# A change to a kernel

A Trainium2 kernel in Tile. Each change is traced through the code before it is run; then its result is given, and at the end why.

## The inputs

From the reference program:

~~~python
D_MODEL = 1024
BATCH = 1
SEQ = 512
DEPTH = 2
DEC_BATCH = 1
DEC_SEQ = 256
PAST_LEN = 128
N_EVEN = (DEPTH + 1) // 2
N_ODD = DEPTH // 2
HY_WIDTH = D_MODEL // 2
HY_SHORT = 3
HY_EMB = 33
HY_BANDS = (HY_EMB - 1) // 2
HY_FILT = 64
HY_INNER = 2
HY_MAX_DECAY = math.log(1e-2) / 0.3
HY_MIN_DECAY = math.log(1e-2) / 1.5
MLA_HEADS = 8
MLA_NOPE = 64
MLA_ROPE = 32
MLA_V = 64
MLA_Q_RANK = 384
MLA_KV_RANK = 256
ROPE_THETA = 10000.0
Q_BLOCK = 128
EVEN_IN = 3 * HY_WIDTH + MLA_Q_RANK + MLA_KV_RANK + MLA_ROPE
EVEN_MIX = HY_WIDTH + MLA_HEADS * MLA_V
CF_WIDTH = D_MODEL // 2
CF_KERNEL = 31
POOL_WIDTH = D_MODEL // 2
POOL_WINDOWS = (2, 4, 8, 16)
POOL_GROUP = POOL_WIDTH // len(POOL_WINDOWS)
ODD_IN = 2 * CF_WIDTH + POOL_WIDTH
ODD_MIX = CF_WIDTH + POOL_WIDTH
D_FF = 4 * D_MODEL
DN_ALPHA = (2 * DEPTH) ** 0.25
DN_BETA = (8 * DEPTH) ** -0.25
LN_EPS = 1e-5
RMS_EPS = 1e-6
kernel_name = 'hyena_mla_conformer_pool_deepnorm_encoder'
_first_inputs = setup_inputs
~~~

The reference program's inputs, by name, type and shape:

~~~text
x_prompt: float32 [1, 512, 1024]
x_sample: float32 [1, 256, 1024]
ev_w_in: float32 [1, 1024, 2208]
hy_conv_w: float32 [1, 3, 1536]
hy_conv_b: float32 [1, 1536]
hy_filt_w1: float32 [1, 33, 64]
hy_filt_b1: float32 [1, 64]
hy_filt_w_inner: float32 [1, 2, 64, 64]
hy_filt_b_inner: float32 [1, 2, 64]
hy_filt_freq: float32 [1, 64]
hy_filt_w_out: float32 [1, 64, 1024]
hy_skip: float32 [1, 512]
mla_q_norm: float32 [1, 384]
mla_w_uq: float32 [1, 384, 768]
mla_kv_norm: float32 [1, 256]
mla_w_ukv: float32 [1, 256, 1024]
ev_w_out: float32 [1, 1024, 1024]
od_w_in: float32 [1, 1024, 1536]
od_b_in: float32 [1, 1536]
cf_dw_w: float32 [1, 31, 512]
cf_dw_b: float32 [1, 512]
cf_ln_g: float32 [1, 512]
cf_ln_b: float32 [1, 512]
pool_w: float32 [1, 4, 128, 128]
pool_scale: float32 [1, 512]
od_w_out: float32 [1, 1024, 1024]
od_b_out: float32 [1, 1024]
ln1_g: float32 [2, 1024]
ln1_b: float32 [2, 1024]
mlp_w1: float32 [2, 1024, 4096]
mlp_w2: float32 [2, 4096, 1024]
ln2_g: float32 [2, 1024]
ln2_b: float32 [2, 1024]
~~~

## The kernel

This version passes the check below. Parts that the changes do not touch are left out, as marked.

~~~python
import math
from contextlib import ExitStack
import numpy as np
import concourse.bass as bass
import concourse.tile as tile
from concourse import mybir
from concourse.masks import make_identity
F32 = mybir.dt.float32
F32R = mybir.dt.float32r
AF = mybir.ActivationFunctionType
ALU = mybir.AluOpType
AX = mybir.AxisListType
P = 128
D = 1024
KD = D // P
LP, LS = 512, 256
T = LP + LS
NT = T // P
SEQS = ((0, LP), (LP, LS))
# ... lines 20 to 23 left out
QSCALE = float(96 ** -0.5)
CK = 31
PADC = CK // 2
WINS = (2, 4, 8, 16)
TWO_PI = 2.0 * math.pi
RC1 = 6.28125
# ... lines 30 to 37 stand in the diff
    return w.reshape(k // P, P, m // P, P).transpose(2, 1, 0, 3)
def _moving_units(w):
    k, n = w.shape
# ... lines 41 to 44 left out
def _constants():
    f = np.float32
    out = {}
    feats = np.zeros((P, T), f)
    decay = np.zeros((8, P, 512), f)
    dl = np.abs(np.linspace(math.log(1e-2) / 1.5, math.log(1e-2) / 0.3, 512)).astype(f)
    bands = np.linspace(1e-4, 15, 16).astype(f)[None, :]
    n = 0
    for s, (off, L) in enumerate(SEQS):
# ... lines 54 to 67 left out
        nj = h // P
        fw, inv = [], []
# ... lines 70 to 80 left out
    tab = np.ones((3, P, T), f)
    for off, L in SEQS:
# ... lines 83 to 89 left out
    sel = np.zeros((P, P), f)
# ... lines 91 to 93 left out
    rc = np.zeros((4, T), f)
    for g, w in enumerate(WINS):
        for off, L in SEQS:
            pos = np.arange(L)
            st, en = np.clip(pos - w // 2, 0, L), np.clip(pos + w // 2, 0, L)
# ... lines 99 to 101 left out
def _layout(i):
# ... lines 103 to 109 left out
    kr = w[:, 2176:]
    kr = np.concatenate([kr, kr[:, 16:], kr[:, :16], np.zeros((D, 64), w.dtype)], 1)
# ... lines 112 to 133 left out
    pad = lambda a: np.concatenate([a, np.zeros((a.shape[0], P - a.shape[1]), a.dtype)], 1)
    cols = [
        np.concatenate([_cols(g["hy_conv_w"][0][j]) for j in range(3)], 1),
# ... lines 137 to 149 stand in the diff
    for l in range(2):
        rows += [g["ln1_g"][l], g["ln1_b"][l], g["ln2_g"][l], g["ln2_b"][l]]
    out["rows"] = np.stack(rows + [g["od_b_out"][0]])
    out["skip"] = g["hy_skip"]
    fw = np.zeros((P, 3, P), out["cols"].dtype)
    fw[:33, 0, :64] = g["hy_filt_w1"][0]
# ... lines 156 to 158 left out
    fo = np.zeros((P, 1024), out["cols"].dtype)
# ... lines 160 to 162 left out
class _Encoder:
    def __init__(self, tc, d, outs):
        self.tc, self.nc, self.d, self.outs = tc, tc.nc, d, outs
        self.n = self.nw = 0
        self.nraw = {}
    def pool(self, name, bufs=1, side=None, space=None, reuse="tile"):
        kw = {}
        if side:
# ... lines 171 to 177 stand in the diff
        self.n += 1
# ... lines 179 to 185 stand in the diff
        elif eng == "pool":
            self.nc.gpsimd.tensor_copy(dst, src)
        else:
            self.nc.vector.tensor_copy(dst, src)
    def lo(self, dst, src, hi, eng="dve"):
        e = self.nc.vector if eng == "dve" else self.nc.gpsimd
        e.tensor_tensor(out=dst, in0=src, in1=hi.bitcast(F32), op=ALU.subtract)
    def split(self, h, l, src, he="act", le="dve"):
        self.hi(h, src, he)
        self.lo(l, src, h, le)
# ... lines 196 to 200 left out
    def weights(self, src, n=1024):
        with self.tc.high_priority():
            pool = self.ring()
            raw = self.raw(pool)
            self.nc.sync.dma_start(raw[:, :n], src)
            h = self.t(pool, [P, 1024], "wh", F32R)
            l = self.t(pool, [P, 1024], "wl", F32R)
            self.split(h[:, :n], l[:, :n], raw[:, :n])
        return h, l
    def mm3(self, out, a, b, start, stop):
        mm = self.nc.tensor.matmul
        mm(out, a[0], b[0], start=start, stop=False)
# ... lines 213 to 219 stand in the diff
            xs = [q[:, k % 4, off : off + n] for q in x[k // 4]]
            self.mm3(out, (wh[:, k], wl[:, k]), xs, k == 0, k == KD - 1)
    def quads(self, pool, tag="quad"):
        return [
            tuple(self.t(pool, [P, 4, T], tag, F32R) for _ in range(2)) for _ in range(2)
# ... lines 225 to 249 stand in the diff
                with self.pool("l2") as lp:
                    x = self.out_proj("w_oo", mix, (2, 3, 0, 1), xp2, 4, lp)
                xs.close()
                self.mlp(1, x, 6, None)
            tail.close()
    def setup(self):
# ... lines 256 to 272 stand in the diff
            self.nc.sync.dma_start(v, self.d["rows"][r + j : r + j + 1, :].to_broadcast([P, D]))
        return rows
    def newton(self, out, var, tmp, eng):
        nc = self.nc
        eng.tensor_tensor(out=tmp, in0=out, in1=out, op=ALU.mult)
        nc.vector.tensor_tensor(out=tmp, in0=tmp, in1=var, op=ALU.mult)
# ... lines 279 to 287 left out
    def stats(self, t, pool):
        nc = self.nc
        st = self.t(pool, [P, 2, 6], "st", bufs=2)
# ... lines 291 to 295 left out
    def layer_norm(self, t, rows, pool, xq):
        nc = self.nc
        acc, mv = self.acc[t], self.stats(t, pool)
        nb = mv[:, 3:4]
        nc.vector.tensor_scalar(out=nb, in0=mv[:, 0:1], scalar1=mv[:, 2:3], scalar2=-1.0, op0=ALU.mult, op1=ALU.mult)
        for h, eng in enumerate((nc.gpsimd, nc.vector)):
            sl = slice(h * 512, h * 512 + 512)
# ... lines 303 to 310 left out
        for h in (1, 0):
            ps = self.bank("a")
            for j in range(4):
                k = 4 * h + j
# ... lines 315 to 326 stand in the diff
                    for j in range(2):
                        k = 2 * kp + j
                        a = [q[:, k % 4, t * P : t * P + P] for q in mix[k // 4]]
                        b = [w[:, j * 512 : j * 512 + 512] for w in ws[kp]]
                        self.mm3(ps, a, b, i + j == 0, i == len(kps) - 1 and j == 1)
                av = self.acc[t][:, c * 512 : c * 512 + 512]
                nc.vector.scalar_tensor_tensor(out=av, in0=av, scalar=ALPHA, in1=ps, op0=ALU.mult, op1=ALU.add)
                if c == 1:
                    self.layer_norm(t, rows, lp, xq)
        return xq
    def mlp(self, l, x, row, xp):
        nc = self.nc
        w1, w2 = self.d[f"w1_{l}"], self.d[f"w2_{l}"]
        with self.pool("ml") as mp:
            rows = self.ln_rows(mp, row)
            xq = None
            hid = {}
            def up(ms):
                rs, wus = {}, {}
# ... lines 346 to 353 left out
                for m in ms:
                    h = self.t(mp, [P, T], "hh", F32R, bufs=8)
                    lo = self.t(mp, [P, T], "hl", F32R, bufs=8)
                    sq = self.t(mp, [P, T], "sq", bufs=2)
# ... lines 358 to 372 left out
            for e in range(9):
# ... lines 374 to 384 left out
                else:
                    if xp:
                        xq = self.quads(xp)
                    ws = [[self.weights(w2[c, 2 * e + j]) for j in range(2)] for c in range(2)]
                    for t in range(NT):
                        for c in range(2):
                            down_unit(e, c, t, ws[c])
                        self.layer_norm(t, rows, mp, xq)
            return xq
# ... lines 394 to 414 stand in the diff
        for k in range(KD):
            st = self.buf(eb)
            self.nc.sync.dma_start(st, self.d["xT"][k, :, :LP])
            self.split(x[k // 4][0][:, k % 4, :LP], x[k // 4][1][:, k % 4, :LP], st)
        for k in range(0, KD, 2):
            st = self.buf(eb).rearrange("p (k t) -> p k t", k=2)
            self.nc.sync.dma_start(st, self.d["xT"][k : k + 2, :, LP:].rearrange("k p t -> p k t"))
            h, l = (q[:, k % 4 : k % 4 + 2, LP:] for q in x[k // 4])
            self.split(h, l, st)
# ... lines 424 to 442 stand in the diff
            nc.vector.tensor_scalar(out=n, in0=n, scalar1=RMAGIC, scalar2=None, op0=ALU.subtract)
# ... lines 444 to 455 stand in the diff
        n = nj * L // 2
        m = [self.t(pool, [P, 2, n], f"m{s}{e}{q}", F32R) for q in "hl"]
        for f in range(2):
            raw = self.tmp(sp)[:, :n]
            self.nc.sync.dma_start(raw, self.d[f"mat{s}"][:, src, f * n : f * n + n])
            self.split(m[0][:, f], m[1][:, f], raw, "act", "pool")
# ... lines 462 to 480 stand in the diff
                    dec2 = dec
                    if e == 0 and j == 0:
                        dec2 = self.tmp(sp)
                        nc.sync.dma_start(dec2, d["decay"][6 + s])
# ... lines 485 to 491 stand in the diff
                    for name, op, dst in (("s", ALU.add, hs), ("d", ALU.subtract, hd)):
# ... lines 493 to 499 stand in the diff
                    yield
            self.mats[s] = [self.matrix(gp, s, e, e, sp) for e in range(2)]
            yield
            self.G.append([])
            for kt in range(nj):
                self.G[s].append(self.freq(s, kt, hs, hd, lambda q: self.gt[s][kt][q], sp))
                yield
    def freq(self, s, kt, c_in, s_in, out, sp):
        nc = self.nc
        nj = SEQS[s][1] // 256
        r = []
        for f, src in ((0, c_in), (1, s_in)):
            pss = []
            for e in range(2):
                ps = self.bank("b")
                mh, ml = self.mats[s][e]
                for j in range(nj):
                    a = [m[:, f, j, kt * P : kt * P + P] for m in (mh, ml)]
                    self.mm3(ps, a, src[e, j], j == 0, j == nj - 1)
                pss.append(ps)
            odd = self.tmp(sp)
            nc.scalar.activation(odd, pss[1], AF.Copy)
            lo_, mi_ = out(2 * f), out(2 * f + 1)
            nc.vector.tensor_tensor(out=lo_, in0=pss[0], in1=odd, op=ALU.add)
            if f == 0:
                nc.vector.tensor_tensor(out=mi_, in0=pss[0], in1=odd, op=ALU.subtract)
            else:
# ... lines 527 to 545 stand in the diff
                nc.vector.tensor_scalar(
                    out=var[:, off : off + n], in0=ps[:, :n], scalar1=1.0 / (cnt * P), scalar2=RMS_EPS,
                    op0=ALU.mult, op1=ALU.add,
                )
            nc.scalar.activation(rs, var, AF.Ln)
            nc.scalar.activation(rs, rs, AF.Exp, scale=-0.5)
            self.newton(rs, var, self.t(sp, [P, T], "fa", bufs=2), nc.gpsimd)
            for i in range(cnt):
# ... lines 554 to 622 stand in the diff
                nc.gpsimd.tensor_tensor(out=zc, in0=zc, in1=conv[s][2], op=ALU.mult)
                z[c].append(zc)
        for _ in side:
            pass
        self.zT = []
        for s, (off, L) in enumerate(SEQS):
            zt = {}
            for e in range(2):
                for j in range(L // 256):
                    ps = self.bank("b")
                    for c in range(4):
                        src = z[c][s].rearrange("p (t e) -> p e t", e=2)[:, e, j * P : j * P + P]
                        nc.tensor.transpose(ps[:, c * P : c * P + P], src, self.ident)
                    zh, zl = (self.buf(eb, F32R) for _ in range(2))
# ... lines 637 to 662 stand in the diff
                    p1 = self.tmp(sp)
                    p2 = self.tmp(sp)
                    tt(V, p1, a, g, ALU.mult)
                    tt(G_, p2, b, q, ALU.mult)
                    tt(V, p1, p1, p2, ALU.subtract)
# ... lines 668 to 672 left out
                outs = []
                for o, a, b, op in (
                    (t1, ya, yb, ALU.add), (t2, wa, wb, ALU.subtract),
                    (gr, ya, yb, ALU.subtract), (gm, wa, wb, ALU.add),
                ):
                    tt(V, o, a, b, op)
# ... lines 679 to 692 stand in the diff
                x0 = self.x0[c][:, off : off + L].rearrange("p (t e) -> p e t", e=2)
                V.tensor_tensor(out=x0, in0=x0, in1=ps[:, :L].rearrange("p (e t) -> p e t", e=2), op=ALU.mult)
                src = self.x0[c][:, off : off + L]
# ... lines 696 to 729 stand in the diff
            if o == 0:
                w[p] = self.weights(d["w_qk"][p])
                wk = [v[:, 768:].rearrange("p (k m) -> p k m", k=2) for v in w[p]]
                for off, n in SEQS:
                    ps = self.bank("a")
                    for k in range(2):
                        self.mm3(
                            ps[:, :n], [v[:, k] for v in wk], [c[:, 3 + k, off : off + n] for c in cn], k == 0, k == 1
                        )
                    for kk, (a, b) in zip(K[p % 2], ((0, 64), (64, 128))):
                        self.split(kk[0][a:b, off : off + n], kk[1][a:b, off : off + n], ps[a:b, :n])
            wq = [v[:, :768].rearrange("p (h k m) -> p h k m", h=2, k=3) for v in w[p]]
            qf = self.t(ap, [P, T], "qf", bufs=1)
            q = [self.t(ap, [P, T], f"q{i}", F32R, bufs=2) for i in range(2)]
            for off, n in SEQS:
                ps = self.bank("a")
                for k in range(3):
                    self.mm3(
                        ps[:, :n], [v[:, o, k] for v in wq], [c[:, k, off : off + n] for c in cn], k == 0, k == 2
                    )
                nc.vector.tensor_tensor(
                    out=qf[:, off : off + n], in0=ps[:, :n], in1=tab[o][:, off : off + n], op=ALU.mult
                )
            self.split(q[0], q[1], qf, "act", "pool")
# ... lines 754 to 765 stand in the diff
                in1=mx.unsqueeze(2).to_broadcast([P, NT, P]),
                op=ALU.mult,
# ... lines 768 to 773 stand in the diff
            if hd < 7:
                nxt = prep(hd + 1)
            if o == 0:
                op = self.t(ap, [P, T], "op", bufs=1)
                rs = self.t(ap, [P, T], "rs", bufs=1)
# ... lines 779 to 801 stand in the diff
        nc.scalar.activation(rs[a : a + 64, off : off + L], po[b : b + 64, :L], AF.Copy)
        nc.scalar.activation(op[a : a + 64, off : off + L], po[a : a + 64, :L], AF.Copy)
# ... lines 804 to 809 stand in the diff
                df.append(self.pool_in(op, x, j))
            mix = self.quads(xp)
            for j in range(4):
                self.pool_out(op, df[j], j, mix[1])
            for c in range(2):
                bo = self.t(op, [P, 512], "nv", bufs=4)
                sl = slice(c * 512, c * 512 + 512)
# ... lines 817 to 822 left out
    def conformer_tile(self, op, x, j):
        nc, d = self.nc, self.d
        W = T + 3 * PADC
# ... lines 826 to 830 left out
        for off, n in SEQS:
# ... lines 832 to 836 left out
        for i, (off, n) in enumerate(SEQS):
# ... lines 838 to 862 left out
    def conformer_norm(self, op, co, mix):
        nc = self.nc
        for i, (off, L) in enumerate(SEQS):
            nq = L // P
            nt = []
            for t in range(nq):
                ps = self.bank("a")
                c0 = off + PADC * i + t * P
                for j in range(4):
                    nc.tensor.transpose(ps[:, j * P : j * P + P], co[j][:, c0 : c0 + P], self.ident)
                st = self.t(op, [P, 6], "st", bufs=2)
# ... lines 874 to 886 left out
    def pool_in(self, op, x, g):
        nc, d = self.nc, self.d
        PD = 8
        W = T + 3 * PD
# ... lines 891 to 893 left out
        wu = self.weights(d["w_oi"][8 + g])
        for i, (off, n) in enumerate(SEQS):
# ... lines 896 to 899 left out
        rc = self.t(op, [P, T], "rcn", bufs=1)
        nc.sync.dma_start(rc, d["rcount"][g : g + 1, :].to_broadcast([P, T]))
        cur, lo, hi = u, 0, W
        sh = [(1, 0), (1, 1), (2, 2), (4, 4)]
# ... lines 904 to 912 left out
        for i, (off, n) in enumerate(SEQS):
# ... lines 914 to 924 left out
        dh = self.t(op, [P, T], "dh", F32R, bufs=1)
        dl = self.t(op, [P, T], "dl", F32R, bufs=1)
        self.split(dh, dl, df)
        for off, n in SEQS:
# ... lines 929 to 945 left out
    outs = []
# ... lines 947 to 953 left out
~~~

## The check

Each version is built for the chip and then run in the instruction-level simulator with its race detector on. The run must end, and the outputs must be finite and agree with the reference within bounds. A version can fail by a data race, a semaphore race, a deadlock, NaN or inf, wrong values, a read of memory that it has not written, or a refusal by the build. The simulator fills memory that was never written with NaN and refuses most reads of bytes that still belong to an earlier tile. Tile gives a tile its slot at its first write; tiles of one tag take their slots in the order in which the code first writes them, while other ready work may be reordered; a deadlock over slots is found when the kernel is built.

## Change 1, to the kernel above

~~~diff
--- before.py
+++ after.py
@@ -30,8 +30,8 @@
 RC2 = float(np.float32(TWO_PI - RC1))
 RMAGIC = 12582912.0
 GRP = ((0, 384), (384, 384))
-C_CW, C_CB, C_QN, C_KN, C_BI = 0, 36, 48, 51, 53
-C_DW, C_DB, C_CG, C_CBB, C_PS, C_FI = 65, 189, 193, 197, 201, 205
+C_CW, C_CB, C_QN, C_KN, C_FI = 0, 36, 48, 51, 53
+C_BI, C_DW, C_DB, C_CG, C_CBB, C_PS = 57, 69, 193, 197, 201, 205
 NCOL = 209
 def _feature_units(w):
     k, m = w.shape
@@ -137,13 +137,13 @@
         _cols(g["hy_conv_b"][0]),
         _cols(g["mla_q_norm"][0]),
         _cols(g["mla_kv_norm"][0]),
+        pad(np.stack([g["hy_filt_b1"][0], *g["hy_filt_b_inner"][0], g["hy_filt_freq"][0]])).T,
         _cols(g["od_b_in"][0])[:, order],
         g["cf_dw_w"][0].T.reshape(4, P, CK).transpose(1, 0, 2).reshape(P, 4 * CK),
         _cols(g["cf_dw_b"][0]),
         _cols(g["cf_ln_g"][0]),
         _cols(g["cf_ln_b"][0]),
         _cols(g["pool_scale"][0]),
-        pad(np.stack([g["hy_filt_b1"][0], *g["hy_filt_b_inner"][0], g["hy_filt_freq"][0]])).T,
     ]
     out["cols"] = np.concatenate(cols, 1)
     rows = []
@@ -171,7 +171,7 @@
             kw["side"] = side
         if space is not None:
             kw["space"] = space
-        else:
+        if space != bass.MemoryType.DRAM:
             kw["reuse_waits"] = reuse
         return self.tc.tile_pool(name=name, bufs=bufs, **kw)
     def t(self, pool, shape, tag, dt=F32, bufs=None):
@@ -179,7 +179,10 @@
         kw = {} if bufs is None else {"bufs": bufs}
         return pool.tile(shape, dt, tag=tag, name=f"{tag}_{self.n}", **kw)
     def bank(self, tag):
-        return self.t(self.psum, [P, 512], tag)
+        return self.t(self.psum, [P, 512], tag, bufs=self.banks[tag])
+    def psum_pool(self, stack, **banks):
+        self.banks = banks
+        self.psum = stack.enter_context(self.pool("ps", space=bass.MemoryType.PSUM))
     def hi(self, dst, src, eng="act"):
         if eng == "act":
             self.nc.scalar.activation(dst, src, AF.Copy)
@@ -213,7 +216,12 @@
         mm(out, a[0], b[1], start=False, stop=False)
         mm(out, a[1], b[0], start=False, stop=stop)
     def col(self, c):
+        c -= self.col0
         return self.cols[:, c : c + 1]
+    def load_cols(self, pool, a, b):
+        self.col0 = a
+        self.cols = self.t(pool, [P, b - a], "cols")
+        self.nc.sync.dma_start(self.cols, self.d["cols"][:, a:b])
     def feature_tile(self, out, wu, x, off, n):
         wh, wl = (w.rearrange("p (k m) -> p k m", k=KD) for w in wu)
         for k in range(KD):
@@ -225,25 +233,22 @@
         ]
     def run(self):
         tc = self.tc
-        with self.pool("cp") as self.cp, self.pool("ps", 4, space=bass.MemoryType.PSUM) as self.psum, self.pool(
-            "dr", space=bass.MemoryType.DRAM
-        ) as self.dr:
+        with self.pool("cp") as self.cp, self.pool("dr", space=bass.MemoryType.DRAM) as self.dr:
             self.setup()
             tail = ExitStack()
             ra = tail.enter_context(self.pool("ra", 2))
             self.rings, self.nraw[ra] = [ra], 2
             with self.pool("mx", 4, side="right") as mx:
                 mix = self.even_mixer(mx)
+                self.psum_pool(tail, a=4, b=4)
                 tok = tail.enter_context(self.pool("tok"))
                 rb = tail.enter_context(self.pool("rb", 3))
-                self.rings, self.nraw[rb] = [ra, rb, ra, rb, rb], 1
+                self.rings, self.nraw[rb], self.nw = [ra, ra, rb, rb, rb], 1, 4
                 xs = ExitStack()
                 xp = xs.enter_context(self.pool("xp", 4))
                 self.acc = [self.t(tok, [P, D], f"acc{t}") for t in range(NT)]
-                for t in range(NT):
-                    self.nc.sync.dma_start(self.acc[t], self.d["xtok"][t])
                 with self.pool("l1") as lp:
-                    x = self.out_proj("w_eo", mix, (0, 1, 2, 3), xp, 0, lp)
+                    x = self.out_proj("w_eo", mix, (0, 1, 2, 3), xp, 0, lp, True)
             x = self.mlp(0, x, 2, xp)
             mix = self.odd_mixer(x, xp)
             with self.pool("xp2", 4, side="right") as xp2:
@@ -256,17 +261,9 @@
         nc, cp = self.nc, self.cp
         self.ident = self.t(cp, [P, P], "ident")
         make_identity(nc, self.ident)
-        self.cols = self.t(cp, [P, NCOL], "cols")
-        nc.sync.dma_start(self.cols, self.d["cols"])
+        self.load_cols(cp, 0, C_BI)
         self.ones = self.t(cp, [P, P], "ones", F32R)
-        self.nones = self.t(cp, [P, P], "nones", F32R)
         nc.scalar.activation(self.ones, self.ident, AF.Copy, scale=0.0, bias=1.0)
-        nc.scalar.activation(self.nones, self.ident, AF.Copy, scale=0.0, bias=-1.0)
-        self.sel = self.t(cp, [P, P], "sel", F32R)
-        with self.pool("su") as su:
-            sel = self.t(su, [P, P], "self")
-            nc.sync.dma_start(sel, self.d["sel"])
-            nc.vector.tensor_copy(self.sel, sel)
     def ln_rows(self, pool, r):
         rows = [self.t(pool, [P, D], f"row{j}") for j in range(2)]
         for j, v in enumerate(rows):
@@ -315,12 +312,16 @@
                 nc.tensor.transpose(ps[:, j * P : j * P + P], acc[:, k * P : k * P + P], self.ident)
             src = ps.rearrange("p (j t) -> p j t", j=4)
             self.split(xq[h][0][:, :, t * P : t * P + P], xq[h][1][:, :, t * P : t * P + P], src)
-    def out_proj(self, wname, mix, kps, xp, row, lp):
+    def out_proj(self, wname, mix, kps, xp, row, lp, first=False):
         nc = self.nc
-        rows = self.ln_rows(lp, row)
         xq = self.quads(xp)
         for c in range(2):
             ws = {kp: self.weights(self.d[wname][c, kp]) for kp in kps}
+            if first:
+                for t in range(NT):
+                    nc.sync.dma_start(self.acc[t][:, c * 512 : c * 512 + 512], self.d["xtok"][t][:, c * 512 : c * 512 + 512])
+            if c == 1:
+                rows = self.ln_rows(lp, row)
             for t in range(NT):
                 ps = self.bank("b")
                 for i, kp in enumerate(kps):
@@ -394,21 +395,29 @@
     def even_mixer(self, mx):
         nc, d = self.nc, self.d
         x = self.quads(mx)
-        self.spill = self.t(self.dr, [P, 6, T], "spill")
-        with self.pool("eb") as eb:
+        self.spill = [self.t(self.dr, [P, 6, T], f"spill{q}") for q in "hl"]
+        with self.pool("eb") as eb, ExitStack() as es:
+            self.psum_pool(es, a=4, b=4)
+            self.h3 = self.t(eb, [P, T], "f3")
+            self.fo = self.t(eb, [P, 1024], "fo")
+            self.gt = [[[self.t(eb, [P, 512], f"g{s}{kt}{q}") for q in range(4)] for kt in range(2 - s)] for s in range(2)]
             with self.pool("s1") as sp:
-                self.load_x(x, eb)
-                self.filter_net(eb, sp)
-                self.mla_in(x, sp)
+                wu = self.weights(d["w_mla"][5])
+                with self.tc.high_priority():
+                    self.load_x(x, eb)
+                self.mla_in(x, eb, sp, wu, self.filter_net(eb, sp))
             with self.pool("s2") as sp:
-                self.hyena_in(x, eb, sp, self.filter_freq(eb, sp))
+                self.x0 = [self.t(sp, [P, T], f"x0{c}") for c in range(4)]
+                self.tmp(sp)
+                gates = self.hyena_in(x, eb, sp, self.filter_freq(eb, sp))
                 mix = self.quads(mx)
-                self.hyena_freq(eb, sp, mix[0])
-        with self.pool("at") as ap:
+                self.hyena_freq(eb, sp, mix[0], gates)
+        with self.pool("at") as ap, ExitStack() as es:
+            self.psum_pool(es, a=2, s=2, b=2, o=2)
             self.attention(ap, mix[1])
         return mix
     def tmp(self, sp):
-        return self.t(sp, [P, 512], "tp", bufs=6)
+        return self.t(sp, [P, 512], "tp", bufs=5)
     def buf(self, pool, dt=F32):
         return self.t(pool, [P, 512], "zy", dt, bufs=16)
     def load_x(self, x, eb):
@@ -424,19 +433,19 @@
     def filter_net(self, gp, sp):
         nc, d = self.nc, self.d
         self.mats = [None, None]
-        self.gt = [[[self.t(gp, [P, 512], f"g{s}{kt}{q}") for q in range(4)] for kt in range(2 - s)] for s in range(2)]
-        h = self.t(sp, [P, T], "fh", bufs=2)
-        nc.sync.dma_start(h, d["feats"])
-        fw = self.t(sp, [P, 3, P], "fw")
+        h = [self.buf(gp)[:, :n] for off, n in SEQS]
+        for v, (off, n) in zip(h, SEQS):
+            nc.sync.dma_start(v, d["feats"][:, off : off + n])
+        fw = self.buf(gp)[:, : 3 * P].rearrange("p (i m) -> p i m", i=3)
         nc.sync.dma_start(fw, d["filt_w"])
         fb = self.t(sp, [P, 3], "fb")
         freq = self.col(C_FI + 3)
         nc.vector.tensor_scalar(out=fb, in0=self.cols[:, C_FI : C_FI + 3], scalar1=freq, scalar2=None, op0=ALU.mult)
         for i in range(3):
             arg = self.t(sp, [P, T], "fa", bufs=2)
-            for off, n in GRP:
+            for v, (off, n) in zip(h, SEQS):
                 ps = self.bank("b")
-                nc.tensor.matmul(ps[:, :n], fw[:, i], h[:, off : off + n], start=True, stop=True)
+                nc.tensor.matmul(ps[:, :n], fw[:, i], v, start=True, stop=True)
                 nc.scalar.activation(arg[:, off : off + n], ps[:, :n], AF.Identity, bias=fb[:, i : i + 1], scale=freq)
             n = self.t(sp, [P, T], "fn", bufs=1)
             nc.vector.tensor_scalar(out=n, in0=arg, scalar1=1.0 / TWO_PI, scalar2=RMAGIC, op0=ALU.mult, op1=ALU.add)
@@ -444,12 +453,15 @@
             nc.vector.scalar_tensor_tensor(out=arg, in0=n, scalar=-RC1, in1=arg, op0=ALU.mult, op1=ALU.add)
             nc.vector.scalar_tensor_tensor(out=arg, in0=n, scalar=-RC2, in1=arg, op0=ALU.mult, op1=ALU.add)
             nc.vector.tensor_scalar(out=arg, in0=arg, scalar1=-3.1415925, scalar2=3.1415925, op0=ALU.max, op1=ALU.min)
-            h = self.t(sp, [P, T], "fh", bufs=2)
-            nc.scalar.activation(h, arg, AF.Sin)
-        self.h3 = [self.t(gp, [P, T], f"f3{q}", F32R) for q in "hl"]
-        for off, L in SEQS:
-            v = [q[:, off : off + L].rearrange("p (e t) -> p e t", e=2) for q in self.h3]
-            self.split(v[0], v[1], h[:, off : off + L].rearrange("p (t e) -> p e t", e=2))
+            if i < 2:
+                h = [self.buf(gp)[:, :n] for off, n in SEQS]
+            for v, (off, n) in zip(h, SEQS):
+                a = arg[:, off : off + n]
+                if i == 2:
+                    v = self.h3[:, off : off + n].rearrange("p (e t) -> p e t", e=2)
+                    a = a.rearrange("p (t e) -> p e t", e=2)
+                nc.scalar.activation(v, a, AF.Sin)
+            yield
     def matrix(self, pool, s, e, src, sp):
         L = SEQS[s][1]
         nj = L // 256
@@ -462,19 +474,19 @@
         return [v.rearrange("p f (j k) -> p f j k", j=nj) for v in m]
     def filter_freq(self, gp, sp):
         nc, d = self.nc, self.d
-        fo = self.weights(d["filt_o"])
+        fo = self.fo
+        nc.sync.dma_start(fo, d["filt_o"])
         self.G = []
         i = 0
         for s, (off, L) in enumerate(SEQS):
             nj = L // 256
             hs, hd = {}, {}
-            sk = self.tmp(sp)[0:1, :]
+            sk = self.buf(gp)[0:1, :]
             nc.sync.dma_start(sk, d["skip"])
-            nc.vector.tensor_scalar(out=sk, in0=sk, scalar1=1.0 / L, scalar2=None, op0=ALU.mult)
             for e in range(2):
                 for j in range(nj):
                     col = off + e * (L // 2) + j * P
-                    a = [q[:, col : col + P] for q in self.h3]
+                    a = self.h3[:, col : col + P]
                     dec = self.tmp(sp)
                     nc.sync.dma_start(dec, d["decay"][i])
                     i += 1
@@ -485,7 +497,7 @@
                     kk = []
                     for q in range(2):
                         ps = self.bank("b")
-                        self.mm3(ps, a, [w[:, q * 512 : q * 512 + 512] for w in fo], True, True)
+                        nc.tensor.matmul(ps, a, fo[:, q * 512 : q * 512 + 512], start=True, stop=True)
                         kv = self.tmp(sp)
                         nc.vector.tensor_tensor(out=kv, in0=ps, in1=(dec, dec2)[q], op=ALU.mult)
                         kk.append(kv)
@@ -493,7 +505,9 @@
                         v = self.tmp(sp)
                         nc.gpsimd.tensor_tensor(out=v, in0=kk[0], in1=kk[1], op=op)
                         if name == "s" and e == 0 and j == 0:
-                            nc.vector.tensor_tensor(out=v[0:1, :], in0=v[0:1, :], in1=sk, op=ALU.add)
+                            nc.vector.scalar_tensor_tensor(
+                                out=v[0:1, :], in0=sk, scalar=1.0 / L, in1=v[0:1, :], op0=ALU.mult, op1=ALU.add
+                            )
                         hh, hl = (self.buf(gp, F32R) for _ in range(2))
                         self.split(hh, hl, v)
                         dst[e, j] = (hh, hl)
@@ -527,19 +541,26 @@
                 nc.vector.tensor_tensor(out=mi_, in0=odd, in1=pss[0], op=ALU.subtract)
             r += [lo_, mi_]
         return r
-    def mla_in(self, x, sp):
+    def mla_in(self, x, eb, sp, wu, side):
         nc, d = self.nc, self.d
-        groups = (("k", C_KN, 3, 2), ("q", C_QN, 0, 3))
+        groups = ((C_QN, 0, 3, "cq"), (C_KN, 3, 2, "ck"))
+        for tag, n in (("sv", 2), ("fn", 1), ("fa", 2), ("ck", 2), ("cq", 3)):
+            self.t(sp, [P, T], tag, bufs=n)
         todo = []
-        def finish(cf, c0, i0, cnt, sqs):
-            ss = [self.bank("b") for _ in SEQS]
-            for ps, (off, n) in zip(ss, SEQS):
-                for i, sq in enumerate(sqs):
+        def save(i, v):
+            h = self.t(sp, [P, T], "sv", bufs=2)
+            self.split(h.bitcast(F32R), v.bitcast(F32R), v)
+            for q in range(2):
+                nc.sync.dma_start(self.spill[q][:, i], (h, v)[q])
+        def squares(ss, sq, first, last):
+            with self.tc.high_priority():
+                for ps, (off, n) in zip(ss, SEQS):
                     for q in range(2):
                         nc.tensor.matmul(
                             ps[:, :n], self.ones, sq[q][:, off : off + n],
-                            start=i + q == 0, stop=i == cnt - 1 and q == 1,
+                            start=first and q == 0, stop=last and q == 1,
                         )
+        def finish(cf, c0, i0, cnt, ss):
             rs = self.t(sp, [P, T], "fn")
             var = self.t(sp, [P, T], "fa", bufs=2)
             for ps, (off, n) in zip(ss, SEQS):
@@ -554,69 +575,89 @@
                 nc.vector.scalar_tensor_tensor(
                     out=cf[i], in0=cf[i], scalar=self.col(c0 + i), in1=rs, op0=ALU.mult, op1=ALU.mult
                 )
-                nc.sync.dma_start(self.spill[:, i0 + i], cf[i])
-        for nm, c0, i0, cnt in groups:
-            cf = [self.t(sp, [P, T], "cf", bufs=5) for i in range(cnt)]
-            sqs = []
+                save(i0 + i, cf[i])
+        late = []
+        tab = {off: self.buf(eb)[:, :n] for off, n in SEQS}
+        for off, n in SEQS:
+            nc.sync.dma_start(tab[off], d["ropetab"][2][:, off : off + n])
+        st = self.buf(eb)[:, :P]
+        nc.sync.dma_start(st, d["sel"])
+        sel = self.t(sp, [P, P], "sel", F32R)
+        nc.vector.tensor_copy(sel, st)
+        kr = self.t(sp, [P, T], "fa", bufs=2)
+        kh = self.t(sp, [P, T], "sqh", F32R, bufs=2)
+        kl = self.t(sp, [P, T], "sql", F32R, bufs=2)
+        for off, n in SEQS:
+            ps = self.bank("a")
+            self.feature_tile(ps[:, :n], wu, x, off, n)
+            nc.vector.tensor_tensor(out=kr[:, off : off + n], in0=ps[:, :n], in1=tab[off][:, :n], op=ALU.mult)
+        self.split(kh, kl, kr)
+        def rope_key():
+            ko = [self.t(sp, [P, T], "sqh", F32R, bufs=2), self.t(sp, [P, T], "sql", F32R, bufs=2)]
+            for off, n in SEQS:
+                ps = self.bank("a")
+                nc.tensor.matmul(ps[:, :n], sel, kh[:, off : off + n], start=True, stop=False)
+                nc.tensor.matmul(ps[:, :n], sel, kl[:, off : off + n], start=False, stop=True)
+                self.split(*(v[:, off : off + n] for v in ko), ps[:, :n])
+            for q in range(2):
+                nc.sync.dma_start(self.spill[q][:, 5], ko[q].bitcast(F32))
+        for c0, i0, cnt, tag in groups:
+            cf = [self.t(sp, [P, T], tag, bufs=cnt) for i in range(cnt)]
+            ss = [self.bank("b") for _ in SEQS]
             for i in range(cnt):
                 wu = self.weights(d["w_mla"][i0 + i])
-                sh = self.t(sp, [P, T], "sqh", F32R, bufs=3)
                 for off, n in SEQS:
                     ps = self.bank("a")
                     self.feature_tile(ps[:, :n], wu, x, off, n)
                     nc.scalar.activation(cf[i][:, off : off + n], ps[:, :n], AF.Copy)
-                sq = self.t(sp, [P, T], "fa", bufs=2)
-                sl = self.t(sp, [P, T], "sql", F32R, bufs=3)
+                if i0 + i == 0:
+                    rope_key()
+                next(side, None)
+                if late:
+                    squares(*late.pop())
+                if todo:
+                    finish(*todo.pop())
+                sh = self.t(sp, [P, T], "sqh", F32R, bufs=2)
+                sl = self.t(sp, [P, T], "sql", F32R, bufs=2)
                 nc.scalar.activation(sh, cf[i], AF.Square)
+                sq = self.t(sp, [P, T], "sq")
                 nc.gpsimd.tensor_tensor(out=sq, in0=cf[i], in1=cf[i], op=ALU.mult)
                 self.lo(sl, sq, sh)
-                sqs.append((sh, sl))
-                if todo:
-                    finish(*todo.pop())
-            todo.append((cf, c0, i0, cnt, sqs))
-        wu = self.weights(d["w_mla"][5])
-        tab = self.t(sp, [P, T], "fh", bufs=2)
-        nc.sync.dma_start(tab, d["ropetab"][2])
-        kr = self.t(sp, [P, T], "fa", bufs=2)
-        kh = self.t(sp, [P, T], "sqh", F32R, bufs=3)
-        kl = self.t(sp, [P, T], "sql", F32R, bufs=3)
-        for off, n in SEQS:
-            ps = self.bank("a")
-            self.feature_tile(ps[:, :n], wu, x, off, n)
-            nc.vector.tensor_tensor(out=kr[:, off : off + n], in0=ps[:, :n], in1=tab[:, off : off + n], op=ALU.mult)
+                late.append((ss, (sh, sl), i == 0, i == cnt - 1))
+            todo.append((cf, c0, i0, cnt, ss))
+        squares(*late.pop())
         finish(*todo.pop())
-        self.split(kh, kl, kr)
-        ko = self.t(sp, [P, T], "fn")
-        for off, n in SEQS:
-            ps = self.bank("a")
-            nc.tensor.matmul(ps[:, :n], self.sel, kh[:, off : off + n], start=True, stop=False)
-            nc.tensor.matmul(ps[:, :n], self.sel, kl[:, off : off + n], start=False, stop=True)
-            nc.scalar.activation(ko[:, off : off + n], ps[:, :n], AF.Copy)
-        nc.sync.dma_start(self.spill[:, 5], ko)
     def hyena_in(self, x, eb, sp, side):
         nc, d = self.nc, self.d
-        self.x0 = [self.t(sp, [P, T], f"x0{c}") for c in range(4)]
-        tmp = [lambda: self.t(sp, [P, 512], "zc0", bufs=8), lambda: self.t(sp, [P, 256], "zc1", bufs=5)]
+        tmp = [lambda: self.t(sp, [P, 512], "zc0", bufs=8), lambda: self.t(sp, [P, 256], "zc1", bufs=4)]
         z = []
+        def unit(m, dst):
+            wu = self.weights(d["w_hy"][m])
+            w = [self.col(C_CW + 12 * j + m) for j in range(3)]
+            for s, (off, n) in enumerate(SEQS):
+                ps = self.bank("a")
+                self.feature_tile(ps[:, :n], wu, x, off, n)
+                v = dst[s]
+                nc.scalar.activation(v, ps[:, :n], AF.Identity, bias=self.col(C_CB + m), scale=w[1])
+                nc.vector.scalar_tensor_tensor(
+                    out=v[:, 1:n], in0=ps[:, : n - 1], scalar=w[0], in1=v[:, 1:n], op0=ALU.mult, op1=ALU.add
+                )
+                nc.vector.scalar_tensor_tensor(
+                    out=v[:, : n - 1], in0=ps[:, 1:n], scalar=w[2], in1=v[:, : n - 1], op0=ALU.mult, op1=ALU.add
+                )
+        def gates():
+            for c in range(4):
+                unit(c, [self.x0[c][:, off : off + n] for off, n in SEQS])
+                yield
         for c in range(4):
             conv = [{}, {}]
-            for br in (1, 2, 0):
-                m = 4 * br + c
-                wu = self.weights(d["w_hy"][m])
-                w = [self.col(C_CW + 12 * j + m) for j in range(3)]
-                for s, (off, n) in enumerate(SEQS):
-                    ps = self.bank("a")
-                    self.feature_tile(ps[:, :n], wu, x, off, n)
-                    v = self.x0[c][:, off : off + n] if br == 0 else tmp[s]()
-                    nc.scalar.activation(v, ps[:, :n], AF.Identity, bias=self.col(C_CB + m), scale=w[1])
-                    nc.vector.scalar_tensor_tensor(
-                        out=v[:, 1:n], in0=ps[:, : n - 1], scalar=w[0], in1=v[:, 1:n], op0=ALU.mult, op1=ALU.add
-                    )
-                    nc.vector.scalar_tensor_tensor(
-                        out=v[:, : n - 1], in0=ps[:, 1:n], scalar=w[2], in1=v[:, : n - 1], op0=ALU.mult, op1=ALU.add
-                    )
-                    conv[s][br] = v
-                next(side, None)
+            for br in (1, 2):
+                v = [self.t(eb, [P, n], f"ze{s}", bufs=2) if c == 0 else tmp[s]() for s, (_, n) in enumerate(SEQS)]
+                unit(4 * br + c, v)
+                for s in range(2):
+                    conv[s][br] = v[s]
+                for _ in range(2):
+                    next(side, None)
             z.append([])
             for s in range(2):
                 zc = conv[s][1]
@@ -637,26 +678,18 @@
                     self.split(zh, zl, ps)
                     zt[e, j] = (zh, zl)
             self.zT.append(zt)
-    def hyena_freq(self, gp, sp, mix):
+        return gates()
+    def hyena_freq(self, gp, sp, mix, gates):
         nc, d = self.nc, self.d
-        Z = [
-            [
-                self.freq(
-                    s, kt, self.zT[s], self.zT[s],
-                    lambda q: self.t(sp, [P, 512], f"zc{s}", bufs=8 - 3 * s), sp,
-                )
-                for kt in range(L // 256)
-            ]
-            for s, (off, L) in enumerate(SEQS)
-        ]
         tt = lambda e, o, a, b, op: e.tensor_tensor(out=o, in0=a, in1=b, op=op)
         V, G_ = nc.vector, nc.gpsimd
+        Y = [{}, {}]
         for s, (off, L) in enumerate(SEQS):
-            h, nj = L // 2, L // 256
-            inv = [self.matrix(gp, s, 0, 2, sp), self.mats[s][1]]
-            Y = {}
-            for kt in range(nj):
-                zr, zm, sr, sm = Z[s][kt]
+            for kt in range(L // 256):
+                zr, zm, sr, sm = self.freq(
+                    s, kt, self.zT[s], self.zT[s],
+                    lambda q: self.t(sp, [P, 512], "zc0", bufs=8), sp,
+                )
                 gr, gm, br, bm = self.G[s][kt]
                 yy = []
                 for a, b, g, q in ((zr, sr, gr, br), (zm, sm, gm, bm)):
@@ -679,14 +712,19 @@
                     yh, yl = (self.buf(gp, F32R) for _ in range(2))
                     self.split(yh, yl, o)
                     outs.append((yh, yl))
-                Y[kt] = outs
+                Y[s][kt] = outs
+                next(gates)
+        next(gates)
+        for s, (off, L) in enumerate(SEQS):
+            h, nj = L // 2, L // 256
+            inv = [self.matrix(gp, s, 0, 2, sp), self.mats[s][1]]
             for c in range(4):
                 ps = self.bank("a")
                 for e in range(2):
                     n = 0
                     for kt in range(nj):
                         for f in range(2):
-                            a = [y[:, c * P : c * P + P] for y in Y[kt][2 * e + f]]
+                            a = [y[:, c * P : c * P + P] for y in Y[s][kt][2 * e + f]]
                             b = [m[:, f, kt] for m in inv[e]]
                             self.mm3(ps[:, e * h : e * h + h], a, b, n == 0, n == 2 * nj - 1)
                             n += 1
@@ -696,34 +734,20 @@
                 self.split(mix[0][:, c, off : off + L], mix[1][:, c, off : off + L], src)
     def attention(self, ap, mix):
         nc, d = self.nc, self.d
-        st = self.t(ap, [P, 6, T], "V0")
-        for i in (3, 4, 5, 0, 1, 2):
-            nc.sync.dma_start(st[:, i], self.spill[:, i])
         cn = [self.t(ap, [P, 5, T], f"cn{q}", F32R) for q in "hl"]
         K = [[[self.t(ap, [P, T], f"K{r}{i}{q}", F32R) for q in "hl"] for i in range(2)] for r in range(2)]
+        for i in (3, 4, 0, 1, 2):
+            for q in range(2):
+                nc.sync.dma_start(cn[q][:, i].bitcast(F32), self.spill[q][:, i])
+        nc.scalar.activation(self.ones, self.ident, AF.Copy, scale=0.0, bias=-1.0)
         tab = []
-        for i in range(2):
-            tb = self.t(ap, [P, T], f"tab{i}")
-            nc.sync.dma_start(tb, d["ropetab"][i])
+        for r in range(2):
+            tb = self.t(ap, [P, T], f"tab{r}")
+            nc.sync.dma_start(tb, d["ropetab"][r])
             tab.append(tb)
-        self.split(cn[0][:, 3:], cn[1][:, 3:], st[:, 3:5])
-        self.split(cn[0][:, :3], cn[1][:, :3], st[:, :3])
-        for r in range(2):
             for kk, (a, b) in zip(K[r], ((64, 128), (0, 64))):
-                self.split(kk[0][a:b], kk[1][a:b], st[a:b, 5])
-        wv = [w.rearrange("p (k n) -> p k n", k=2) for w in self.weights(d["w_v"])]
-        V = [self.t(ap, [P, NT, 4, 192], f"V{q}", F32R) for q in range(2)]
-        for t in range(NT):
-            ps = self.bank("a")
-            for k in range(2):
-                a = [c[:, 3 + k, t * P : t * P + P] for c in cn]
-                self.mm3(ps, a, [w[:, k] for w in wv], k == 0, k == 1)
-            src = ps.rearrange("p (j o n) -> p j o n", j=4, o=2)
-            for o in range(2):
-                dh, dl = (v[:, t, :, 128 * o : 128 * o + 64] for v in V)
-                self.split(dh, dl, src[:, :, o])
-            nc.scalar.activation(V[0][:, t, :, 64:128], src[:, :, 0], AF.Copy, scale=0.0, bias=1.0)
-            nc.scalar.activation(V[1][:, t, :, 64:128], src[:, :, 0], AF.Copy, scale=0.0)
+                for q in range(2):
+                    nc.sync.dma_start(kk[q][a:b].bitcast(F32), self.spill[q][a:b, 5])
         w = {}
         def prep(hd):
             p, o = hd // 2, hd % 2
@@ -754,12 +778,12 @@
             mx = self.t(ap, [P, NT], "mx", bufs=2)
             for off, L in SEQS:
                 for j in range(off // P, (off + L) // P):
-                    ps = self.bank("a")
+                    ps = self.bank("s")
                     nc.tensor.matmul(
                         ps[:, :L], q[0][:, j * P : j * P + P], K[p % 2][o][0][:, off : off + L], start=True, stop=True
                     )
                     nc.vector.reduce_max(mx[:, j : j + 1], ps[:, :L], axis=AX.X)
-            dg = self.t(ap, [P, NT, P], "dg", F32R, bufs=1)
+            dg = self.t(ap, [P, NT, P], "dg", F32R, bufs=2)
             nc.gpsimd.tensor_tensor(
                 out=dg,
                 in0=self.ident.unsqueeze(1).to_broadcast([P, NT, P]),
@@ -768,6 +792,21 @@
             )
             return q, dg
         nxt = prep(0)
+        wv = [w.rearrange("p (k n) -> p k n", k=2) for w in self.weights(d["w_v"])]
+        V = [self.t(ap, [P, NT, 4, 192], f"V{q}", F32R) for q in range(2)]
+        for t in range(NT):
+            ps = self.bank("b")
+            for k in range(2):
+                a = [c[:, 3 + k, t * P : t * P + P] for c in cn]
+                self.mm3(ps, a, [w[:, k] for w in wv], k == 0, k == 1)
+            src = ps.rearrange("p (j o n) -> p j o n", j=4, o=2)
+            dh, dl = (v[:, t].rearrange("p j (o n) -> p j o n", o=3) for v in V)
+            self.split(dh[:, :, ::2], dl[:, :, ::2], src)
+            for v, c in ((dh, 1.0), (dl, 0.0)):
+                nc.gpsimd.tensor_scalar(
+                    out=v[:, :, 1], in0=self.ident[:, :64].unsqueeze(1).to_broadcast([P, 4, 64]),
+                    scalar1=0.0, scalar2=c, op0=ALU.mult, op1=ALU.add,
+                )
         for hd in range(8):
             p, o = hd // 2, hd % 2
             q, dg = nxt
@@ -779,23 +818,36 @@
             for off, L in SEQS:
                 self.attend(ap, V, K[p % 2][o], q, dg, op, rs, p, o, off, L)
             if o == 1:
-                nc.vector.reciprocal(rs, rs)
-                nc.gpsimd.tensor_tensor(out=op, in0=op, in1=rs, op=ALU.mult)
+                if p < 3:
+                    rc = self.t(ap, [2 * NT, P], "rc", bufs=1)
+                    for i in range(2):
+                        nc.sync.dma_start(
+                            rc[i * NT : i * NT + NT].unsqueeze(0), rs[64 * i : 64 * i + 1].rearrange("o (j q) -> o j q", q=P)
+                        )
+                    nc.vector.reciprocal(rc, rc)
+                    dr = self.t(self.dr, [2, T], "rd", bufs=2)
+                    nc.sync.dma_start(dr.rearrange("o (j q) -> (o j) q", q=P), rc)
+                    for i in range(2):
+                        nc.sync.dma_start(rs[64 * i : 64 * i + 64], dr[i : i + 1].to_broadcast([64, T]))
+                    nc.gpsimd.tensor_tensor(out=op, in0=op, in1=rs, op=ALU.mult)
+                else:
+                    nc.vector.reciprocal(rs, rs)
+                    nc.vector.tensor_tensor(out=op, in0=op, in1=rs, op=ALU.mult)
                 self.split(mix[0][:, p], mix[1][:, p], op)
     def attend(self, ap, V, K, q, dg, op, rs, p, o, off, L):
         nc = self.nc
         t0 = off // P
-        po = self.bank("b")
+        po = self.bank("o")
         for j in range(t0, t0 + L // P):
             ps = self.bank("b")
             a = [k[:, j * P : j * P + P] for k in K]
-            nc.tensor.matmul(ps[:, :L], self.nones, dg[:, t0 : t0 + L // P], start=True, stop=False)
+            nc.tensor.matmul(ps[:, :L], self.ones, dg[:, t0 : t0 + L // P], start=True, stop=False)
             self.mm3(ps[:, :L], a, [v[:, off : off + L] for v in q], False, True)
-            pf = self.t(ap, [P, 512], "pf", bufs=2)
             ph = self.t(ap, [P, 512], "ph", F32R, bufs=2)
             pl = self.t(ap, [P, 512], "pl", F32R, bufs=2)
-            nc.scalar.activation(pf[:, :L], ps[:, :L], AF.Exp, scale=QSCALE)
-            self.split(ph[:, :L], pl[:, :L], pf[:, :L])
+            nc.scalar.activation(ph[:, :L], ps[:, :L], AF.Exp, scale=QSCALE)
+            nc.scalar.activation(ps[:, :L], ps[:, :L], AF.Exp, scale=QSCALE)
+            self.lo(pl[:, :L], ps[:, :L], ph[:, :L])
             v = [w[:, j, p, 64 * o : 64 * o + P] for w in V]
             self.mm3(po[:, :L], v, (ph[:, :L], pl[:, :L]), j == t0, j == t0 + L // P - 1)
         a, b = (0, 64) if o == 0 else (64, 0)
@@ -804,6 +856,7 @@
     def odd_mixer(self, x, xp):
         nc, d = self.nc, self.d
         with self.pool("od", side="right") as op:
+            self.load_cols(op, C_BI, NCOL)
             co, df = [], []
             for j in range(4):
                 co.append(self.conformer_tile(op, x, j))
~~~

### Trace

1. Hunks in order:
   - Column table moved: `C_FI` to 53, `C_BI` to 57, `C_DW` to 69.
   - `reuse_waits` also reaches PSUM pools; banks counted per tag through `psum_pool`.
   - `col` subtracts `col0`; `load_cols` loads slices.
   - `run` reorders pools and rings; `acc` is loaded inside `out_proj`.
   - `nones` and `sel` leave `setup`.
   - `filter_net` becomes a generator on `zy` buffers; `fo` and `h3` become plain fp32.
   - `mla_in` interleaves; `spill` holds high and low parts.
   - `hyena_in` yields `gates`; `hyena_freq` keeps every `Y` before the inverse.
   - Attention reloads `cn` and `K` from `spill`, builds `V` late, exponentiates in PSUM, and takes reciprocals through `rc` and DRAM `rd`.

2. Columns: 36+12+3+2 = 53, +4 = 57, +12 = 69, +124 = 193, then 197, 201, 205, 209. The list in `cols` has the same order. The first load covers 0 to 56, enough for `C_FI : C_FI + 3` and `C_FI + 3`; `odd_mixer` loads 57 to 208. The uses in the left-out conformer lines cannot be seen.

3. PSUM: 4+4 banks, then 2+2+2+2 in attention, then 4+4. Each is eight 2 KiB banks, and the previous stack closes first. In `mla_in`, `ss` of the first group holds two `b` banks and the filter uses the other two. The second group's `ss` is first written in its second trip, after `finish` has read the first pair. No cycle.

4. Is the space enough? `eb`: `f3` 3072, `fo` 4096, twelve `g` 24576, `zy` 32768, `ze` 4096+2048, matrices 16384+4096; total 91136. `cp` is about 1280, `ra` 24576, `mx` 49152. `s1`: ten tiles over `sv`, `fn`, `fa`, `ck`, `cq` 30720, `sq` 3072, `sqh` and `sql` 12288, `sel` 512, `fb` 32; 46624. The sum is 212768 against about 208 KiB. `s2` is 12288+10240+16384+4096 = 43008, smaller. Attention: 30720+24576+6144+36864+6144+3072+12288+64+6144+512+8192 = 134720, with 75008 beside it 209728. All fit, the first only barely.

5. `filter_net` has three yields, and `next(side, None)` is called five times, so it finishes. `fw` and the `h` pairs take 3+2+2 `zy` tiles, with old ones released. The third trip writes all of `h3`, both sequences, in split order. `filter_freq` reads it later with fp32 `fo` on both sides.

6. `mla_in`: `late` and `todo` are popped one trip later. Trip q0 queues squares; q1 and q2 consume; k0 consumes q2's squares and then finishes q; the tail does k. `start` and `stop` fall on first and last. `sqh` has two slots: `kh`, `ko`, then `sh` waits for the rope matmuls, which come first. `save` reads `v` into `h`, then writes the difference over `v`; Tile orders each DMA after the write of its source. All six indices of both spills get written.

7. `zy` in `filter_freq`: at s=0, one `sk` and 16 `hh`/`hl`. The sixteenth needs `sk`'s slot, free after the first add. At s=1 the old sixteen are released by `freq`. Closed.

8. Can `Y` deadlock on 16 `zy` slots? `zT` holds 8+4 = 12. `Y[0][0]` takes 8: four at once, four after `freq(0,1)` frees the eight of `zT[0]`. That `freq` needs four `zc0` slots (eight exist) and one `tp`. `Y[0][1]` gets four, and four more after `freq(1,0)` frees `zT[1]`; its `zc0` slots come from finished `Y[0][0]`. Now sixteen are full, and `Y[1][0]` needs eight that only the inverse of s=0 releases. That inverse stands later in the code but depends on nothing of `Y[1][0]`: it reads `Y[0]`, `mats[0][1]` and a new matrix whose raw tiles need `tp`. The blocked splits hold at most their source tiles; `gr` and `gm` live in `g` tiles, so of `tp` perhaps `t1` and `t2` of five are held (lines 668 to 672 are left out). Ready work may be reordered, so a schedule exists.

9. `mix = self.quads(mx)` is created while `gates` still reads `x`. Slots come at first write, in the inverse, after the fourth `next(gates)` has issued unit 3. Three calls run in the loop and one after: all four `x0` are written before being multiplied. Gate units need `a` banks issued before the inverse's. No cycle.

10. `zc1` with four slots: three surviving products and one second branch at c=3, four in all. `ze` covers c=0.

11. Attention: `ones` is rewritten to -1 after its last printed use as +1; the order against the earlier reads is tracked. `V` is `[v0 | 1 | v1]`, so o=0 reads columns 0 to 127 and o=1 reads 64 to 191, matching `a, b`. `dh[:, :, ::2]` and `src` are both [128,4,2,64]. GpSimd fills from SBUF `ident`, so no PSUM operand. The in-place Exp writes fp32 PSUM, legal for ScalarE; `ph` reads the scores before the overwrite, and `lo` has one PSUM input.

12. Reciprocal path: each half of `rs` has identical rows, so rows 0 and 64 suffice. `rc[i * NT : i * NT + NT].unsqueeze(0)` views [6,128] as [1,6,128], with partitions in the second dim. The Trainium skill's DMA page warns that an SBUF-side pattern whose non-leading dim steps whole partitions builds but mis-addresses, because the partition is taken from dim 0. Here the leading dim has size 1. If it is kept literally, five of the six rows of `rc` in each transfer stay unwritten and `reciprocal` meets them; if unit dims are dropped or the pattern is walked flat, six partitions are filled properly. The printed lines do not decide which. The return through `rd` restores order: partition i*6+j is token block j of head i, and `(o j) q` matches.

13. `out_proj`: `acc` halves are loaded for column half c before use; `rows` exist at c == 1, before `layer_norm`. Nothing is read early.

14. Weighing: no fault is certain on every schedule. The riskiest places are the `unsqueeze(0)` destination, which would show as unwritten rows, and the `zy` pressure at `Y[1][0]`, closed by the independent s=0 inverse. Exact space totals and generator counts close. The forecast is a pass, with the `rc` transfer as the main doubt.

Verdict before the run: it passes the check (chance of passing: 66 in 100).

### Result

The version was refused by the build.

~~~text
ValueError: I-2713: neuron-cc cannot compile the DMA traced at kernel.py:824. Its destination access pattern on rc_540_2712 is [[1, 1], [48, 16], [1, 48]] ([step, count] in elements, after Bass reshaped it to match the other side), starting at element 0. Dim 0 has a step of 1, but dim 0 on SB visits partitions, which are 128 elements apart in this tensor. To stay inside one partition, make that partition dim 0 with a count of 1 and put the steps in later dims, for example tile[p : p + 1, :].rearrange("o (a b) -> o a b", b=...). To visit several partitions, step a multiple of 128 elements, or issue one DMA for each step of dim 0.
  line 1005, in kernel: r = _run(nc, [{f"in_{k}": a for k, a in arrays.items()}], core_ids=[0])
~~~

## Trying a fix

Step 12 found this fault: the destination `rc[i * NT : i * NT + NT].unsqueeze(0)`. The message's `[[1, 1], [48, 16], [1, 48]]` is its 6 × 128 = 768 elements recut as 16 × 48, with the partition lost from dim 0. A repair must keep each `rc` row's partition there; per-row DMAs do.

~~~diff
--- before.py
+++ after.py
@@ -822,7 +822,8 @@
                     rc = self.t(ap, [2 * NT, P], "rc", bufs=1)
                     for i in range(2):
-                        nc.sync.dma_start(
-                            rc[i * NT : i * NT + NT].unsqueeze(0), rs[64 * i : 64 * i + 1].rearrange("o (j q) -> o j q", q=P)
-                        )
+                        for j in range(NT):
+                            nc.sync.dma_start(
+                                rc[i * NT + j : i * NT + j + 1], rs[64 * i : 64 * i + 1, j * P : j * P + P]
+                            )
                     nc.vector.reciprocal(rc, rc)
                     dr = self.t(self.dr, [2, T], "rd", bufs=2)
~~~

Each DMA now moves 128 contiguous elements from one partition to one partition, so any recut stays inside a row. Twelve of them fill `rc` rows 0 to 11 in the order that the return through `rd` expects, and no tile or byte is added. The added DMAs need more ordering by Tile. The larger risk is a fault hidden so far, such as a race or wrong values. Chance of passing: 66 in 100.

The patched version passed the check.

The patched version passed, so one-row transfers satisfy the build and the values agree; it was not run on a chip. The patch cures the fault for the check and keeps the reciprocal on `rc`. It gives up one regrouping transfer per head for six, twelve per pair. Regrouping in DRAM, as `dr` already does on the return, was another place to mend. The pass also bears out that no slot deadlock was hidden.

## Why change 1 failed

The rule is the build's: on SBUF, dim 0 of a DMA's access pattern visits partitions, so its step has to be whole partitions unless its count is 1 and the rest stays inside that partition. The Trainium skill's DMA page gives the same reason: the partition is taken from dim 0 only. Before the change, `nc.vector.reciprocal(rs, rs)` worked on `rs` in place, and no DMA regrouped its row.

On a chip. The build refuses this version, so no program exists and nothing reaches a chip.

The trace in hindsight. Step 12 reached the right line and the right rule, then left it open: "The printed lines do not decide which." The printed view does put the six partitions in dim 1 behind a dim of count 1, the form that the page it cites says mis-addresses. It supposed that dropping unit dims might save the view, or that unwritten rows would show in the run; the build refused first. The return leg, `dr.rearrange("o (j q) -> (o j) q", q=P)` against plain `rc`, keeps partitions in dim 0 and shows the contrast. Step 14 then forecast a pass over this doubt.

The patched version adds no tile and passed, so the tiles fit, as step 4 concluded; the run does not show its totals to the byte. Its pass also shows that the slots around `Y[1][0]`, argued in step 8, did not deadlock, though not that the order was the one described there.

To carry over. When a change moves data between one partition's row and several partitions by DMA, check that dim 0 of each SBUF-side view is the one that visits the partitions. A dim 0 of count 1 is sound where every later dim stays inside that one partition; a leading `unsqueeze(0)` that pushes several partitions into dim 1 does not meet that rule.
